# A change to a kernel

A Trainium2 kernel in raw Bass. Each change is traced through the code before it is run; then its result is given, and at the end why.

## The inputs

From the reference program:

~~~python
D_MODEL = 1024
BATCH = 1
SEQ = 256
DEPTH = 2
MEM_LEN = 256
BRANCH_WIDTH = D_MODEL // 2
N_BRANCH = 4
RWKV_HEAD_DIM = 64
RWKV_HEADS = BRANCH_WIDTH // RWKV_HEAD_DIM
RWKV_LORA = 64
RWKV_GN_EPS = 64e-5
MLA_NOPE = 64
MLA_ROPE = 32
MLA_V = 64
MLA_HEADS = BRANCH_WIDTH // MLA_V
MLA_Q_LORA = 3 * D_MODEL // 8
MLA_KV_LORA = D_MODEL // 4
ROPE_THETA = 10000.0
Q_BLOCK = 128
CONV_KERNEL = 31
XATTN_HEADS = 4
XATTN_HEAD_DIM = BRANCH_WIDTH // XATTN_HEADS
DEEPNORM_ALPHA = (2.0 * DEPTH) ** 0.25
DEEPNORM_BETA = (8.0 * DEPTH) ** -0.25
LN_EPS = 1e-5
RMS_EPS = 1e-6
MASK_VALUE = -1e30
RWKV_SHIFT_COLS = 3 * BRANCH_WIDTH + 2 * RWKV_LORA
SPLIT_SIZES = (
    RWKV_SHIFT_COLS, BRANCH_WIDTH,
    MLA_Q_LORA, MLA_KV_LORA, MLA_ROPE, BRANCH_WIDTH,
    2 * BRANCH_WIDTH, BRANCH_WIDTH,
    BRANCH_WIDTH, BRANCH_WIDTH,
    N_BRANCH * D_MODEL,
)
SPLIT_POINTS = tuple(int(s) for s in np.cumsum(SPLIT_SIZES)[:-1])
IN_COLS = int(sum(SPLIT_SIZES))
CTX_LEN = 256
def setup_inputs(seed=0):
    out = dict(first_inputs(seed))
    for name, value in second_inputs(seed + 1).items():
        if name != "x":
            out[name + "_2"] = value
    return out
def setup_inputs(seed=0):
    import zlib
    import numpy as np
    out = dict(_drawn_inputs(seed))
    spreads = {}
    factors = {'mem': 6.805,
     'b_gate': 8.0,
     'rwkv_w2': 8.0,
     'rwkv_a0': 8.0,
     'rwkv_a2': 2.935,
     'rwkv_k_k': 8.0,
     'rwkv_k_a': 8.0,
     'rwkv_lnx_g': 8.0,
     'rwkv_lnx_b': 8.0,
     'mla_q_norm': 8.0,
     'mla_w_uq': 4.362,
     'mla_kv_norm': 8.0,
     'mla_w_ukv': 3.08,
     'conv_b': 8.0,
     'conv_ln_g': 8.0,
     'conv_ln_b': 8.0,
     'xattn_w_mem_kv': 6.552,
     'b_mod_2': 2.957,
     'g_pre_2': 8.0,
     'g_post_2': 8.0,
     'na_rpb_2': 8.0,
     'swa_sink_2': 8.0}
    for name, (base, spread) in spreads.items():
        noise = np.random.default_rng([zlib.crc32(name.encode()), seed]).standard_normal(out[name].shape)
        drawn = base * np.exp(spread * noise) if base else spread * noise
        out[name] = __import__('jax').numpy.asarray(drawn.astype(out[name].dtype))
    for name, factor in factors.items():
        out[name] = (out[name] * factor).astype(out[name].dtype)
    return out
~~~

## The kernel

This version passes the check below. Parts that the changes do not touch are left out, as marked.

~~~python
import math
from contextlib import ExitStack
import numpy as np
import concourse.bass as bass
from concourse import mybir
F32 = mybir.dt.float32
F32R = mybir.dt.float32r
I32 = mybir.dt.int32
ALU = mybir.AluOpType
ACT = mybir.ActivationFunctionType
AX = mybir.AxisListType
P = 128
D = 1024
# ... lines 14 to 16 left out
DEPTH = 2
W = 512
KW = W // P
HEADS = 8
CHUNK = 64
# ... lines 22 to 36 left out
def stream_of_a_layer():
    def rows(w):
# ... lines 39 to 73 left out
    rows(4)
# ... lines 75 to 77 left out
    rows(5)
# ... lines 79 to 82 left out
    rows(6)
# ... lines 84 to 86 left out
    rows(7)
    columns_of(7)
    gate(0, 1)
    rows(8)
# ... lines 91 to 106 left out
for _name, _n in (("mu", 13), ("w0", 4), ("a0", 4), ("k_k", 4), ("k_a", 4), ("r_k", 4), ("lnx_g", 4),
                  ("lnx_b", 4), ("q_norm", 3), ("kv_norm", 2), ("conv_w", 4 * CONV_K), ("conv_b", 4),
                  ("conv_ln_g", 4), ("conv_ln_b", 4), ("b_gate", 32)):
    VEC1[_name] = _at
    _at += _n
# ... lines 112 to 119 stand in the diff
NCON = _at
def constants():
    c = np.zeros((P, NCON), np.float32)
    r = np.arange(P)[:, None]
    k = np.arange(P)[None, :]
    def put(name, a):
        c[:, CON[name]:CON[name] + a.shape[1]] = a
# ... lines 127 to 139 stand in the diff
    freq = (10000.0 ** (-np.arange(0, 32, 2, dtype=np.float32) / np.float32(32))).astype(np.float32)
    put("inv_freq", freq[np.arange(P) % 16][:, None])
    put("sum4", r % 32 == np.arange(2)[None, :])
    put("rope_sign", np.where(np.arange(P) % 32 < 16, -1.0, 1.0)[:, None])
# ... lines 144 to 157 left out
def first_model(nc, io, x_tok, mod, early, out=None):
    with ExitStack() as ctx:
# ... lines 160 to 183 left out
        bank = ctx.enter_context(nc.psum_tensor("m1_bank", [P, 8, 512], F32))
        def wk(at, n):
            return work[:, at * T:(at + n) * T]
        def units(at, n):
            return wk(at, n).rearrange("p (u t) -> p u t", t=T)
        def c(name, n=P):
            return con[:, CON[name]:CON[name] + n]
        def v(name, i=0, rows=slice(0, P)):
            return vec[rows, VEC1[name] + i:VEC1[name] + i + 1]
        def A(i):
            return bank[:, 2 + i, :]
        ident = c("ident")
# ... lines 196 to 198 left out
        prob = wk(0, 8)
        probT = wk(8, 8).rearrange("p (b q) -> p b q", q=P)
        qf, kf, vm = units(16, 8), units(24, 8), wk(32, 4).rearrange("p (i c) -> p i c", c=W)
# ... lines 202 to 205 left out
        kmT, vmem = units(56, 4), wk(60, 4).rearrange("p (i c) -> p i c", c=W)
# ... lines 207 to 212 left out
        AR = wk(49, 16).rearrange("p (g i s t) -> p g i s t", g=4, i=2, s=4)
        Bf, Kf = units(65, 4), units(69, 4)
        Btm = hT[:, 14:18, :].rearrange("p u t -> p (u t)").rearrange("p (i c) -> p i c", c=W)
        Ktm = hT[:, 18:22, :].rearrange("p u t -> p (u t)").rearrange("p (i c) -> p i c", c=W)
        Vtm = hT[:, 22:26, :].rearrange("p u t -> p (u t)").rearrange("p (i c) -> p i c", c=W)
        bv = hT[:, 26:30, :]
# ... lines 219 to 228 stand in the diff
        Y = hT[:, 44:48, :].rearrange("p u t -> p (u t)").rearrange("p (i c) -> p i c", c=W)
        Ysq = hT[:, 40:44, :].rearrange("p u t -> p (u t)")
        mg = hT[:, 0:8, :]
        def sgate(t):
            return hT[:, 8:12, :] if t % 2 == 0 else ext[:, 0:4, :]
        yln = hT[:, 12:20, :].rearrange("p u t -> p (u t)").rearrange("p (i c) -> p i c", c=D)
        s = {n: ctx.enter_context(nc.semaphore("m1_" + n)) for n in (
            "slot0 slot1 slot2 slot3 loaded c_in c_act mcol_ps vec_in half_in rows_in x_in out_st panel_used bank_free0 bank_free1 "
            "xT_ps xT_sb xT_split high_in split_in branches_read mem_in conv_h conv_pad conv_sg conv_acc mean_ps cen_in csq_in var_ps "
            "cstd_in cnorm conv_act conv_done lat_sq_in lat_ps lat_std lat_n_in q_ps k_ps v_ps q_sb rope_in v_sb kpe_in "
            "sc_ps sm_in exp_in p_in pt_ps pt_sb o_ps o_done ang_in trig_in mixed tanh_in wa_ps wa_in "
            "kk_in ksq_in knorm_ps knorm_in rwkv_f tm_ps tm_in rk_in bonus_ps prod_ps prod_in pow_ps0 pow_ps1 pow_dve0 pow_dve1 pow_act0 pow_act1 "
            "rv_ps rv_in mt_ps mt_in zt_ps zt_in y_ps y_in st_ps st_in ysq_in ystd_req ystd_in yn_in yt_ps yaff_in rw_done sig_in proj_ps merged "
            "wout_ps ln_var ln_std layer_done").split()}
        slot = [s["slot0"], s["slot1"], s["slot2"], s["slot3"]]
        pow_ps, pow_dve, pow_act = ([s[n + "0"], s[n + "1"]] for n in ("pow_ps", "pow_dve", "pow_act"))
        bank_free = [s["bank_free0"], s["bank_free1"]]
        dve_n, act_n = (8, 9), (6, 5)
# ... lines 247 to 278 left out
        def _(pe):
            mm = nc.tensor.matmul
            def transpose(out, in_):
                return nc.tensor.transpose(out, in_, ident)
            with pe.Fori(0, DEPTH) as l:
# ... lines 284 to 474 left out
                for half, rhs in ((0, rsq[0:64, 0, :]), (1, pm[64:128, M_L, :])):
                    rows = slice(half * 64, half * 64 + 64)
                    for k in range(KW):
                        last = mm(A(2 * half + k // 2)[:, (k % 2) * T:(k % 2 + 1) * T],
                                  lora[rows, k * P:(k + 1) * P], rhs, start=True, stop=True)
# ... lines 480 to 482 left out
                pe.wait_ge(s["ksq_in"], l + 1)
                for k in range(KW):
                    last = mm(A(4 + k // 2)[:, (k % 2) * T:(k % 2 + 1) * T], c("head_ones"), rsq[:, k, :],
                              start=True, stop=True)
                last.then_inc(s["knorm_ps"], 1)
# ... lines 488 to 496 left out
                pe.wait_ge(s["rwkv_f"], l + 1)
                for n, src in enumerate((Bf, Kf, pm[:, M_V:M_V + 4, :])):
                    if n == 2:
                        pe.wait_ge(s["tm_in"], 4 * l + 1)
                    for i in range(NT):
                        for k in range(KW):
                            last = transpose(A((2 * n) % 4 + i)[:, k * P:(k + 1) * P], src[:, k, i * P:(i + 1) * P])
                    last.then_inc(s["tm_ps"], 1)
                pe.wait_ge(s["tm_in"], 4 * l + 2)
                pe.wait_ge(s["rk_in"], l + 1)
                for k in range(KW):
                    last = mm(A(4 + k // 2)[:, (k % 2) * T:(k % 2 + 1) * T], c("head_ones"), rsq[:, k, :],
                              start=True, stop=True)
                last.then_inc(s["bonus_ps"], 1)
                for par in range(2):
                    r = slice(64 * par, 64 * par + 64)
                    at = CON["ident"] + 64 * par
                    for i in range(NT):
                        for g in range(4):
# ... lines 516 to 525 stand in the diff
                    k = 2 * l + i
                    pe.wait_ge(s["st_in"], 4 * l + 2 * i + 1)
                    if i:
                        pe.wait_ge(s["y_in"], 2 * l + i)
                    for g in range(4):
# ... lines 531 to 542 stand in the diff
                        elif g == 1:
                            mod_rows(7)
                        elif g == 3 and i == 0:
                            mod_rows(6)
                        elif g == 3:
                            mod_columns(7)
                    pe.wait_ge(s["prod_in"], k * 4 + 4)
                    for q in range(2):
# ... lines 551 to 558 stand in the diff
                        pe.wait_ge(pow_act[q], k * act_n[q] + 1)
                        if q:
                            pe.wait_ge(s["rv_in"], k + 1)
                        heads4(q, N2, U, 3 * q + 2)
                        heads4(q, NT2, N2, 3 * q)
                        heads4(q, N2, NT2, 3 * q + 1).then_inc(pow_ps[q], 1)
                    for q in range(2):
                        pe.wait_ge(pow_dve[q], k * dve_n[q] + 2)
                        pe.wait_ge(pow_act[q], k * act_n[q] + 2)
                        heads4(q, ND, U, 3 * q + 2)
                        heads4(q, NTD, ND, 3 * q).then_inc(pow_ps[q], 1)
                    for q in range(2):
                        pe.wait_ge(pow_dve[q], k * dve_n[q] + 3)
                        pe.wait_ge(pow_act[q], k * act_n[q] + 3)
                        heads4(q, N2, U, 3 * q + 2).then_inc(pow_ps[q], 1)
# ... lines 574 to 582 stand in the diff
                            heads4(q, Tr, G, 3 * q + 2).then_inc(pow_ps[q], 1)
# ... lines 584 to 591 stand in the diff
                    else:
                        gate(0, 1)
                    pe.wait_ge(pow_act[0], k * act_n[0] + 6)
                    pe.wait_ge(pow_dve[1], k * dve_n[1] + 9)
                    chunks = range(2 if i == 0 else 1)
                    for g in range(4):
                        for ch in chunks:
                            rows = slice(64 * ch, 64 * ch + 64)
                            last = mm(A(1 + ch)[:, g * P:(g + 1) * P], UA[rows, g * P:(g + 1) * P],
                                      Btm[rows, i, g * P:(g + 1) * P], start=True, stop=True)
# ... lines 602 to 609 stand in the diff
                        for h in range(HEADS):
                            at = slice(h * 64, (h + 1) * 64)
                            out_ = A(4 + ch)[64 * (h % 2):64 * (h % 2) + 64, (h // 2) * 64:(h // 2 + 1) * 64]
                            mm(out_, Btm[rows, i, at], UV[rows, at], start=h < 2, stop=False, skip_group_check=True)
# ... lines 614 to 621 stand in the diff
                    for ch in range(2):
                        n1 = 2 * i + ch
                        rows = slice(64 * ch, 64 * ch + 64)
                        pe.wait_ge(s["st_in"], 4 * l + n1 + 1)
                        if n1 < 3:
                            for g in range(4):
                                mm(A(4 + ch)[:, g * 64:(g + 1) * 64], MT[:, ch, g, :], S[:, n1 % 2, g, :],
                                   start=False, stop=False, skip_group_check=True)
                            mm(A(4 + ch)[:, 0:T], ident, S[:, n1 % 2, :, :].rearrange("p g v -> p (g v)"),
                               start=False, stop=True, skip_group_check=True).then_inc(s["st_ps"], 1)
                        if ch == 0:
                            pe.wait_ge(s["zt_in"], k + 1)
                        for h in range(HEADS):
                            last = mm(A(3)[rows, h * 64:(h + 1) * 64], AR[:, h // 2, i, 2 + h % 2, rows], S[:, n1 % 2, h // 2, :],
                                      start=False, stop=True, skip_group_check=True)
                    last.then_inc(s["y_ps"], 1)
                    if i == 0:
                        mod_columns(6)
# ... lines 640 to 663 left out
        def _(act):
            a_ = nc.scalar.activation
            act.sem_inc(bank_free[0], 1)
            act.sem_inc(bank_free[1], 1)
# ... lines 668 to 672 left out
            with act.Fori(0, DEPTH) as l:
                def used(name):
                    act.wait_ge(s["panel_used"], l * PANELS1 + PANEL[name] + 1)
                def mod_rows(w):
                    for v in range(2 * w, 2 * w + 2):
                        used(("mod", 2 * v + 1))
                        b = USE[("row", v)][0]
                        a_(mrow[:, (v % 2) * 512:(v % 2 + 1) * 512], bank[:, b, :], ACT.Copy).then_inc(bank_free[b], 1)
                def mod_columns(w):
                    act.wait_ge(s["mcol_ps"], l * PAIRS + w + 1)
                    b = USE[("col", w)][0]
                    a_(mod[:, bass.ds(l * 144 + 16 * w, 16)], bank[:, b, 0:16], ACT.Copy).then_inc(bank_free[b], 1)
                def gate(q, p):
# ... lines 686 to 694 left out
                    if p == 1:
                        act.drain()
                        act.sem_inc(s["sig_in"], 1)
                def high(c_):
                    n = PANEL[("in", c_)]
                    act.wait_ge(slot[n % RING], (l * (PANELS1 // RING) + n // RING + 1) * 16)
                    a_(ws[:, c_ % 3, 0, :], ring[:, n % RING, :], ACT.Copy).then_inc(s["high_in"], 1)
                for n in range(2):
                    used(("mem", n))
                    a_(kmT[:, 2 * n:2 * n + 2, :], bank[:, n, :].rearrange("p (u t) -> p u t", t=T),
                       ACT.Copy).then_inc(bank_free[n], 1)
# ... lines 706 to 710 left out
                for n in range(4):
                    act.wait_ge(s["xT_ps"], 8 * l + n + 1)
                    i, q = n // 2, n % 2
                    a_(xT[:, 4 * q:4 * q + 4, i * P:(i + 1) * P],
                       A(n).rearrange("p (k t) -> p k t", t=P), ACT.Copy).then_inc(s["xT_sb"], 1)
                used(("mem", 3))
                for n in range(2):
                    a_(vmem[:, n, :], bank[:, n, :], ACT.Copy).then_inc(bank_free[n], 1)
                act.wait_ge(s["vec_in"], 32 * (l + 1))
                for n in range(24):
# ... lines 721 to 723 left out
                    a_(hT[:, 2 * n:2 * n + 2, :], bank[:, n % 2, :].rearrange("p (u t) -> p u t", t=T),
                       ACT.Copy if n < 16 else ACT.Silu).then_inc(bank_free[n % 2], 1)
# ... lines 726 to 743 left out
                for n in range(4):
                    act.wait_ge(s["xT_ps"], 8 * l + 4 + n + 1)
                    i, q = n // 2, n % 2
                    a_(xF[:, 4 * q:4 * q + 4, i * P:(i + 1) * P],
                       A(2 + n).rearrange("p (k t) -> p k t", t=P), ACT.Copy).then_inc(s["xT_sb"], 1)
# ... lines 749 to 767 left out
                for a in range(4):
# ... lines 769 to 771 left out
                    for h in range(nh):
                        src = prob[:, h * T:(h + 1) * T] if a < 2 else A(h // 2)[:, (h % 2) * T:(h % 2 + 1) * T]
# ... lines 774 to 786 left out
                    for b in range(nh // 2):
                        last = a_(probT[:, 4 * b:4 * b + 4, :], A(b).rearrange("p (b q) -> p b q", q=P), ACT.Copy)
# ... lines 789 to 801 left out
                act.wait_ge(s["kk_in"], l + 1)
                a_(rsq, kk, ACT.Square).then_inc(s["ksq_in"], 1)
                gate(3, 1)
                act.wait_ge(s["knorm_ps"], l + 1)
                for j in range(2):
                    last = a_(rsq[:, 2 * j:2 * j + 2, :], A(4 + j).rearrange("p (u t) -> p u t", t=T), ACT.Sqrt)
                last.then_inc(s["knorm_in"], 1)
# ... lines 809 to 815 left out
                for n, dst in enumerate((Btm, Ktm, Vtm)):
                    act.wait_ge(s["tm_ps"], 4 * l + n + 1)
                    for i in range(NT):
                        last = a_(dst[:, i, :], A((2 * n) % 4 + i), ACT.Copy)
                    last.then_inc(s["tm_in"], 1)
                act.wait_ge(s["tm_ps"], 4 * l + 4)
# ... lines 822 to 829 stand in the diff
                    if i == 0:
                        gate(7, 1)
                    else:
# ... lines 833 to 848 stand in the diff
                        mod_columns(7)
# ... lines 850 to 856 stand in the diff
                    act.wait_ge(s["y_ps"], k + 1)
                    a_(Y[:, i, :], A(3), ACT.Copy).then_inc(s["y_in"], 1)
                    if i == 0:
# ... lines 860 to 878 left out
        def _(dve):
# ... lines 880 to 885 left out
            dve.sem_inc(s["layer_done"], 1)
# ... lines 887 to 906 left out
            dve.sem_inc(s["ang_in"], 1)
# ... lines 908 to 911 left out
            def over_heads(x, n):
                return x.unsqueeze(1).broadcast_to([x.shape[0], n, x.shape[-1]])
            with dve.Fori(0, DEPTH) as l:
# ... lines 915 to 920 left out
                def merge(q):
# ... lines 922 to 925 left out
                    for j in range(2):
                        to = mg[:, u0 + 2 * j:u0 + 2 * j + 2, :] if t < 2 else sgate(t)[:, 2 * j:2 * j + 2, :]
# ... lines 928 to 933 left out
                    dve.sem_inc(s["merged"], 1)
# ... lines 935 to 956 left out
                dve.sem_inc(s["conv_acc"], 1)
# ... lines 958 to 976 left out
                V.tensor_tensor(conv, conv, over_heads(padded[:, 1, 0:T], KW), ALU.mult).then_inc(s["cnorm"], 1)
# ... lines 978 to 984 left out
                V.tensor_copy(kf[lo, :, :], over_heads(kpe_tmp[lo, 0, :], HEADS)).then_inc(s["kpe_in"], 1)
                for n in range(2):
                    dve.wait_ge(s["q_ps"], 2 * l + n + 1)
                    for j in range(2):
                        b = A(1 + 2 * n + j)
                        hs = slice(4 * n + 2 * j, 4 * n + 2 * j + 2)
# ... lines 991 to 995 left out
                    hs = slice(4 * n, 4 * n + 4)
                    V.tensor_tensor(qf[lo, hs, :], qf[lo, hs, :], rope_tmp[lo, hs, :], ALU.add).then_inc(s["rope_in"], 1)
                dve.wait_ge(s["conv_act"], l + 1)
                V.tensor_tensor(brT[:, 8:12, :], conv, hT[:, U_GC:U_GC + 4, :], ALU.mult).then_inc(s["conv_done"], 1)
                for a in range(4):
# ... lines 1001 to 1003 left out
                    if a < 2:
# ... lines 1005 to 1009 left out
                        V.tensor_reduce(small[:, 0:8], p3, AX.X, ALU.max, negate=True).then_inc(s["sm_in"], 1)
# ... lines 1011 to 1038 left out
                last.then_inc(s["kk_in"], 1)
# ... lines 1040 to 1058 left out
                dve.wait_ge(s["knorm_in"], l + 1)
# ... lines 1060 to 1075 left out
                V.tensor_tensor(Pn.rearrange("p g (c t) -> p (g c) t", t=CHUNK), cum.rearrange("p g (c t) -> p (g c) t", t=CHUNK),
                                over_heads(c("scan", CHUNK), 16), ALU.mult)
# ... lines 1078 to 1086 left out
                V.memset(Pp[:, :, :].rearrange("p g (c t) -> p g c t", t=CHUNK)[:, :, :, 0:1], 1.0)
                dve.drain()
                V.tensor_tensor(Kf, k2, Pn, ALU.mult)
                V.tensor_tensor(Pn, sa, Pn, ALU.mult)
                dve.drain()
                V.tensor_tensor(Bf, kk, Pn, ALU.mult)
                for half in range(2):
                    rows = slice(64 * half, 64 * half + 64)
                    V.scalar_tensor_tensor(AR[rows, :, :, half, :].rearrange("p g i t -> p (g i) t"),
                                           kk[rows, :, :].rearrange("p g (i t) -> p (g i) t", t=P), -1.0,
                                           Pp[rows, :, :].rearrange("p g (i t) -> p (g i) t", t=P), ALU.mult, ALU.mult)
                    V.tensor_tensor(AR[rows, :, :, 2 + half, :].rearrange("p g i t -> p (g i) t"),
                                    pm[rows, M_R:M_R + 4, :].rearrange("p g (i t) -> p (g i) t", t=P),
                                    Pi[rows, :, :].rearrange("p g (i t) -> p (g i) t", t=P), ALU.mult)
                Pend = small[:, 96:112].rearrange("p (g c) -> p g c", g=4)
                V.tensor_copy(Pend, Pi[:, :, :].rearrange("p g (c t) -> p g c t", t=CHUNK)[:, :, :, CHUNK - 1])
                V.memset(S[:, 0, :, :], 0.0)
                dve.drain()
                dve.sem_inc(s["rwkv_f"], 1)
# ... lines 1106 to 1108 left out
                dve.sem_inc(s["rk_in"], 1)
                merge(6)
                dve.wait_ge(s["bonus_ps"], l + 1)
                for j in range(2):
                    V.tensor_tensor(bv[:, 2 * j:2 * j + 2, :], A(4 + j).rearrange("p (u t) -> p u t", t=T),
                                    pm[:, M_V + 2 * j:M_V + 2 * j + 2, :], ALU.mult)
                dve.drain()
                dve.wait_ge(s["tm_in"], 4 * l + 3)
# ... lines 1117 to 1154 stand in the diff
                    if i == 0:
                        merge(7)
                    dve.wait_ge(s["mt_ps"], k + 1)
                    for ch in range(2 if i == 0 else 1):
                        last = V.tensor_tensor(MT[:, ch, :, :], four(A(1 + ch)), over_heads(c("head_ones"), 4), ALU.mult)
                    last.then_inc(s["mt_in"], 1)
                    dve.wait_ge(s["zt_ps"], k + 1)
                    for par in range(2):
                        rows = slice(64 * par, 64 * par + 64)
                        last = V.tensor_tensor(AR[rows, :, i, 2 + par, :], four(A(0)[rows, :]), AR[rows, :, i, 2 + par, :], ALU.add)
                    last.then_inc(s["zt_in"], 1)
                    for ch in range(2):
                        n1 = 2 * i + ch
                        if n1 < 3:
                            dve.wait_ge(s["st_ps"], 3 * l + n1 + 1)
                            V.tensor_tensor(S[:, (n1 + 1) % 2, :, :], A(4 + ch)[:, 0:T].rearrange("p (g v) -> p g v", g=4),
                                            Pend[:, :, n1:n1 + 1].broadcast_to([P, 4, 64]), ALU.mult).then_inc(s["st_in"], 1)
                dve.wait_ge(s["y_in"], 2 * l + 2)
                Y3 = Y[:, :, :].rearrange("p i (h c) -> p (i h) c", c=64)
                V.tensor_reduce(small[:, 32:48], Y3, AX.X, ALU.add)
# ... lines 1175 to 1177 left out
                V.tensor_tensor(Y3, Y3, small[:, 32:48].unsqueeze(2).broadcast_to([P, 16, 64]), ALU.subtract).then_inc(s["ystd_req"], 1)
                dve.wait_ge(s["ysq_in"], l + 1)
                V.tensor_reduce(small[:, 32:48], Ysq.rearrange("p (h c) -> p h c", c=64), AX.X, ALU.add).then_inc(s["ystd_req"], 1)
# ... lines 1181 to 1184 left out
                V.tensor_tensor(Y3, Y3, small[:, 48:64].unsqueeze(2).broadcast_to([P, 16, 64]), ALU.mult).then_inc(s["yn_in"], 1)
# ... lines 1186 to 1190 left out
                dve.sem_inc(s["rw_done"], 1)
# ... lines 1192 to 1210 left out
                dve.sem_inc(s["ln_var"], 1)
# ... lines 1212 to 1227 left out
                dve.sem_inc(s["layer_done"], 1)
                dve.sem_inc(s["x_in"], 1)
# ... lines 1230 to 1240 left out
def layout_first(inp):
# ... lines 1242 to 1244 left out
    rows = np.zeros((DEPTH, 2 * D), np.float32)
    splits = np.cumsum([1664, 512, 384, 256, 32, 512, 1024, 512, 512, 512])
    for l in range(DEPTH):
# ... lines 1248 to 1250 left out
        put = panels[l * PANELS1:(l + 1) * PANELS1]
# ... lines 1252 to 1287 left out
        rows[l] = np.concatenate([inp["ln_g"][l], inp["ln_b"][l]])
# ... lines 1289 to 1301 left out
HS = 4
HD = 64
PANELS2 = 80
AT_W1A, AT_W2A, AT_IN, AT_V, AT_OUT, AT_W1B, AT_W2B = 0, 22, 33, 41, 43, 47, 69
F_AQ, F_BQ, F_BQS, F_FU, F_BKS, F_AK, F_BK = 0, 3, 6, 9, 11, 12, 15
CON2 = {}
_at = 0
for _name, _n in (("ident", 128), ("ones", 128), ("cos", 256), ("sin", 256), ("dft_d", 256), ("dft_c", 512),
                  ("dft_s", 512), ("window", 512), ("columns", 512)):
# ... lines 1311 to 1315 left out
def constants_second():
    c = np.zeros((P, NCON2), np.float32)
    def put(name, a):
        c[:, CON2[name]:CON2[name] + a.shape[1]] = a
# ... lines 1320 to 1329 left out
    same = (p[:, None] // HD == p[None, :] // HD)
# ... lines 1331 to 1334 left out
    both = lambda a: a.reshape(NT, P, T).transpose(1, 0, 2).reshape(P, NT * T)
# ... lines 1336 to 1342 left out
def second_model(nc, io, x_tok, mod, early, out):
    with ExitStack() as ctx:
# ... lines 1345 to 1354 left out
        rows = sb("rows", [P, 2, D])
        bias = sb("bias", [P, NT, 6, T])
        aT_low = sb("aT_low", [P, KD, T2], F32R)
        with ExitStack() as attention:
            prob = attention.enter_context(nc.sbuf_tensor("m2_prob", [P, 3, 2 * T2], F32))
        hs = sb("hs", [P, HS, 2, T2], F32R)
# ... lines 1361 to 1365 left out
        bank = ctx.enter_context(nc.psum_tensor("m2_bank", [P, 8, 512], F32))
# ... lines 1367 to 1373 left out
        def c(name, n=P, at=0):
            return con[:, CON2[name] + at:CON2[name] + at + n]
        def tok(i):
            return x_tok[:, i, :] if i < NT else ctx_tok[:, i - NT, :]
        ident = early["con"][:, CON["ident"]:CON["ident"] + P]
# ... lines 1379 to 1504 left out
        def _(pe):
# ... lines 1506 to 1642 left out
            for l in range(DEPTH):
# ... lines 1644 to 1684 left out
                def scores(n):
                    _, i, g = ITEMS[n]
                    q0, k0, step = (F_AQ, F_AK, 1) if g < 3 else (F_BQ, F_BK, 0)
# ... lines 1688 to 1769 left out
        def _(act):
# ... lines 1771 to 1787 left out
            def scaled(e, i):
                act.wait_ge(s["rn_in"], IN_TILES[e] + i + 1)
                a_(y[:, i, :], tok(i), ACT.Copy, scale=small[:, 4 + i:5 + i]).then_inc(s["xn_in"], 1)
            def high(e, st, j0):
# ... lines 1792 to 1800 left out
                for j in (j0 + 1, j0):
                    if j == j0:
                        act.wait_ge(s["op_in"], 2 * base + j0 // 2 + 1)
                    a_(aT[:, 2 * j:2 * j + 2, st * T:(st + 1) * T], bank[:, 4 * st + j, :].rearrange("p (k t) -> p k t", t=T),
                       ACT.Copy).then_inc(s["aT_in"], 1)
# ... lines 1806 to 1841 left out
            def feed_forward(l, sub, e, f, tiles):
# ... lines 1843 to 1847 left out
                def high_hidden(u, g):
                    a_(hs[:, u % HS, 0, 0:tiles * P], hidT[:, bass.ds(g * 2 + u, 1), 0:tiles * P]
                       .rearrange("p o t -> p (o t)"), ACT.Copy).then_inc(s["hs_in"], 1)
# ... lines 1851 to 1875 left out
            for l in range(DEPTH):
# ... lines 1877 to 1891 left out
                def value_rows(i):
# ... lines 1893 to 1896 left out
                    a_(v_tok[:, i, :], bank[:, 4 + i, :], ACT.Copy).then_inc(s["v_in"], 1)
# ... lines 1898 to 1914 left out
                def copy_transposes(n):
                    nk = 4 if ITEMS[n][1] < NT else 2
                    act.wait_ge(s["pt_ps"], n + 1)
                    a_(probT[:, n % 2, :, :].rearrange("p (h b) q -> p h b q", h=2)[:, :, 0:nk, :],
                       bank[:, 4:6, 0:nk * P].rearrange("p h (b q) -> p h b q", q=P), ACT.Copy).then_inc(s["pt_sb"], 1)
                def high_out(n):
                    _, i, g = ITEMS[n]
                    act.wait_ge(s["o_ps"], n + 1)
                    a_(aT[:, g, i * P:(i + 1) * P], bank[:, 6 + n % 2, 0:P], ACT.Copy).then_inc(s["o_high"], 1)
# ... lines 1924 to 1947 left out
        def _(dve):
# ... lines 1949 to 1951 left out
            dve.sem_inc(s["h_free"], 2)
# ... lines 1953 to 1968 left out
            dve.sem_inc(s["mods_in"], 1)
# ... lines 1970 to 1980 left out
            def residual(e, i):
                halves = lambda x: x.rearrange("p (h c) -> p h c", h=2)
# ... lines 1983 to 1989 left out
                V.tensor_tensor(halves(tok(i)), halves(tok(i)), out, ALU.add).then_inc(s["x_new"], 1)
            def normed(e, i):
                dve.wait_ge(s["sd_in"], IN_TILES[e] + i + 1)
                inverse(small[:, 4 + i:5 + i], small[:, i:i + 1])
                dve.sem_inc(s["rn_in"], 1)
# ... lines 1995 to 2085 left out
                    V.tensor_tensor(bias[:, i, :, :], bias[:, i, :, :], bc(c("columns", T, i * T), 6), ALU.add)
# ... lines 2087 to 2155 left out
def layout_second(inp):
# ... lines 2157 to 2159 left out
    for l in range(DEPTH):
        put = panels[l * PANELS2:(l + 1) * PANELS2]
# ... lines 2162 to 2185 left out
def program(nc, io, out):
    with ExitStack() as ctx:
        x_tok = ctx.enter_context(nc.sbuf_tensor("x_tok", [P, NT, D], F32))
        mod = ctx.enter_context(nc.sbuf_tensor("mod", [P, DEPTH * 9 * KD * 2], F32))
        early = {"vec": ctx.enter_context(nc.sbuf_tensor("m2_vec", [P, NVEC2], F32)),
                 "con": ctx.enter_context(nc.sbuf_tensor("m1_con", [P, NCON], F32)),
# ... lines 2192 to 2195 left out
def kernel(**inputs):
    import concourse.bacc as bacc
    from concourse.bass_utils import run_bass_kernel_spmd
    inputs = {name: np.asarray(a) for name, a in inputs.items()}
# ... lines 2200 to 2208 left out
~~~

## The check

Each version is built for the chip and then run in the instruction-level simulator with its race detector on. The run must end, and the outputs must be finite and agree with the reference within bounds. A version can fail by a data race, a semaphore race, a deadlock, NaN or inf, wrong values, a read of memory that it has not written, or a refusal by the build. The simulator fills memory that was never written with NaN and refuses most reads of bytes that still belong to an earlier tile.

## Change 1, to the kernel above

~~~diff
--- before.py
+++ after.py
@@ -112,8 +112,8 @@
 NVEC1 = _at
 CON = {}
 _at = 0
-for _name, _n in (("ident", 128), ("ones", 128), ("head_ones", 128), ("diag16_T", 128), ("lower_T", 128),
-                  ("lower_incl_T", 128), ("diag16", 128), ("off16", 128), ("off32", 128), ("scan", 64),
+for _name, _n in (("ident", 128), ("ones", 128), ("head_ones", 128), ("diag16_T", 64), ("lower_T", 64),
+                  ("lower_incl_T", 64), ("diag16", 64), ("off16", 64), ("off32", 64), ("ident64", 64), ("scan", 64),
                   ("causal", 512), ("inv_freq", 1), ("rope_sign", 1), ("sum4", 2)):
     CON[_name] = _at
     _at += _n
@@ -127,13 +127,14 @@
     put("ident", r == k)
     put("ones", np.ones((P, P)))
     put("head_ones", r // 64 == k // 64)
-    same = r // CHUNK == k // CHUNK
-    put("lower_T", same & (k > r))
-    put("lower_incl_T", same & (k >= r))
-    put("diag16", (r // 16 == k // 16) & (r > k))
-    put("diag16_T", (r // 16 == k // 16) & (k > r))
-    put("off16", (r // 32 == k // 32) & (r // 16 > k // 16))
-    put("off32", same & (r // 32 > k // 32))
+    r64, k64 = r % CHUNK, np.arange(CHUNK)[None, :]
+    put("lower_T", k64 > r64)
+    put("lower_incl_T", k64 >= r64)
+    put("diag16", (r64 // 16 == k64 // 16) & (r64 > k64))
+    put("diag16_T", (r64 // 16 == k64 // 16) & (k64 > r64))
+    put("off16", (r64 // 32 == k64 // 32) & (r64 // 16 > k64 // 16))
+    put("off32", r64 // 32 > k64 // 32)
+    put("ident64", r64 == k64)
     put("scan", np.broadcast_to(np.arange(CHUNK)[None, :] != 0, (P, CHUNK)))
     keys = np.arange(T)[None, :]
     put("causal", np.concatenate([np.where(keys <= r + P * i, 0.0, -1e30) for i in range(NT)], axis=1))
@@ -219,10 +220,10 @@
         S = hT[:, 30:32, :].rearrange("p n (g v) -> p n g v", g=4)
         X = hT[:, 36:44, :].rearrange("p u t -> p (u t)").rearrange("p (i h s c) -> p i h s c", i=NT, h=HEADS, s=2)
         def mat(at):
-            return wk(at, 4).rearrange("p (h t) -> p h t", h=HEADS)
+            return wk(at, 2).rearrange("p (h t) -> p h t", h=HEADS)
         ND, E1, E2, NTD, MKT, QbT, QkT, U, Tr, N2, NT2, G = (mat(4 * i) for i in range(12))
         def mats(at, n, step=1):
-            return wk(at * 4, (n - 1) * step * 4 + 4).rearrange("p (m h t) -> p m h t", h=HEADS, t=P)[:, ::step, :, :]
+            return wk(at * 4, (n - 1) * step * 4 + 4).rearrange("p (m x h t) -> p m x h t", x=2, h=HEADS, t=CHUNK)[:, ::step, 0, :, :]
         UX = wk(32, 4).rearrange("p (s h c) -> p s h c", s=2, h=HEADS)
         UA, UV = wk(32, 2), wk(34, 2)
         MT = wk(36, 4).rearrange("p (c g k) -> p c g k", c=2, g=4)
@@ -516,10 +517,12 @@
                             last = nc.tensor.transpose(A(2 + par)[:, (4 * i + g) * 64:(4 * i + g + 1) * 64],
                                                        AR[r, g, i, par, :], con[r, at:at + 64])
                 last.then_inc(s["tm_ps"], 1)
+                halves = (slice(0, CHUNK), slice(CHUNK, P))
                 def heads4(q, lhsT, rhs, b):
                     for h in range(4 * q, 4 * q + 4):
-                        last = mm(A(b)[:, (h % 4) * P:(h % 4 + 1) * P], lhsT[:, h, :], rhs[:, h, :],
-                                  start=True, stop=True)
+                        for r in halves:
+                            last = mm(A(b)[r, (h % 4) * CHUNK:(h % 4 + 1) * CHUNK], lhsT[r, h, :], rhs[r, h, :],
+                                      start=True, stop=True)
                     return last
                 pe.wait_ge(s["tm_in"], 4 * l + 4)
                 for i in range(NT):
@@ -531,12 +534,14 @@
                         if g >= 2:
                             pe.wait_ge(s["prod_in"], k * 4 + g - 1)
                         b = 3 * (g % 2)
-                        rhs = AR[:, g, i, :, :].rearrange("p s t -> p (s t)")
-                        mm(A(b), Bf[:, g, i * P:(i + 1) * P], rhs, start=True, stop=True)
-                        mm(A(b + 1), Kf[:, g, i * P:(i + 1) * P], rhs, start=True, stop=True)
+                        for x, src in ((0, Bf), (1, Kf)):
+                            for r in halves:
+                                mm(A(b + x)[r, 0:4 * CHUNK].rearrange("p (s t) -> p s t", s=4),
+                                   src[:, g, i * P + r.start:i * P + r.stop], AR[:, g, i, :, r], start=True, stop=True)
                         for par in range(2):
-                            last = mm(A(b + 2)[:, par * P:(par + 1) * P], AR[:, g, i, par, :],
-                                      Bf[:, g, i * P:(i + 1) * P], start=True, stop=True)
+                            for r in halves:
+                                last = mm(A(b + 2)[r, par * CHUNK:(par + 1) * CHUNK], AR[:, g, i, par, r],
+                                          Bf[:, g, i * P + r.start:i * P + r.stop], start=True, stop=True)
                         last.then_inc(s["prod_ps"], 1)
                         if g == 1 and i == 0:
                             gate(7, 1)
@@ -551,8 +556,9 @@
                         heads4(q, NTD, ND, 3 * q)
                         heads4(q, ND, NTD, 3 * q + 1).then_inc(pow_ps[q], 1)
                     for h in range(HEADS):
-                        last = mm(A(5)[:, h * 64:(h + 1) * 64], MKT[:, h, :], Vtm[:, i, h * 64:(h + 1) * 64],
-                                  start=True, stop=True)
+                        for r in halves:
+                            last = mm(A(5)[r, h * 64:(h + 1) * 64], MKT[r, h, :], Vtm[r, i, h * 64:(h + 1) * 64],
+                                      start=True, stop=True)
                     last.then_inc(s["rv_ps"], 1)
                     for q in range(2):
                         pe.wait_ge(pow_dve[q], k * dve_n[q] + 1)
@@ -574,9 +580,12 @@
                     for level, E in enumerate((E1, E2)):
                         for q in range(2):
                             pe.wait_ge(pow_dve[q], k * dve_n[q] + 4 + 2 * level)
+                            heads4(q, E, U, 3 * q + 1)
                             for h in range(4 * q, 4 * q + 4):
-                                transpose(A(3 * q)[:, (h % 4) * P:(h % 4 + 1) * P], U[:, h, :])
-                            heads4(q, E, U, 3 * q + 1).then_inc(pow_ps[q], 1)
+                                for r in halves:
+                                    last = mm(A(3 * q)[r, (h % 4) * CHUNK:(h % 4 + 1) * CHUNK], U[r, h, :], c("ident64", CHUNK)[r, :],
+                                              start=True, stop=True)
+                            last.then_inc(pow_ps[q], 1)
                         for q in range(2):
                             pe.wait_ge(pow_dve[q], k * dve_n[q] + 5 + 2 * level)
                             pe.wait_ge(pow_act[q], k * act_n[q] + 4 + level)
@@ -584,8 +593,9 @@
                     for q in range(2):
                         pe.wait_ge(pow_dve[q], k * dve_n[q] + 8)
                         for h in range(4 * q, 4 * q + 4):
-                            last = mm(A(3 * q)[:, (h % 4) * P:(h % 4 + 1) * P], U[:, h, :],
-                                      X[:, i, h, :, :].rearrange("p s c -> p (s c)"), start=True, stop=True)
+                            for r in halves:
+                                last = mm(A(3 * q)[r, (h % 4) * P:(h % 4 + 1) * P], U[r, h, :],
+                                          X[r, i, h, :, :].rearrange("p s c -> p (s c)"), start=True, stop=True)
                         last.then_inc(pow_ps[q], 1)
                     if i == 0:
                         branch(7)
@@ -602,8 +612,9 @@
                     last.then_inc(s["mt_ps"], 1)
                     for h in range(HEADS):
                         at = slice(h * 64, (h + 1) * 64)
-                        last = mm(A(0)[64 * (h % 2):64 * (h % 2) + 64, (h // 2) * P:(h // 2 + 1) * P], UA[:, at], QbT[:, h, :],
-                                  start=True, stop=True)
+                        for r in halves:
+                            last = mm(A(0)[64 * (h % 2):64 * (h % 2) + 64, (h // 2) * P + r.start:(h // 2) * P + r.stop],
+                                      UA[r, at], QbT[r, h, :], start=True, stop=True)
                     last.then_inc(s["zt_ps"], 1)
                     for ch in chunks:
                         rows = slice(64 * ch, 64 * ch + 64)
@@ -614,8 +625,9 @@
                             mm(out_, Ktm[rows, i, at], Vtm[rows, i, at], start=False, stop=False, skip_group_check=True)
                     for h in range(HEADS):
                         at = slice(h * 64, (h + 1) * 64)
-                        mm(A(3)[:, at], QkT[:, h, :], Vtm[:, i, at], start=h == 0, stop=False, skip_group_check=True)
-                        mm(A(3)[:, at], QbT[:, h, :], UV[:, at], start=False, stop=False, skip_group_check=True)
+                        for r in halves:
+                            mm(A(3)[r, at], QkT[r, h, :], Vtm[r, i, at], start=h == 0, stop=False, skip_group_check=True)
+                            mm(A(3)[r, at], QbT[r, h, :], UV[r, at], start=False, stop=False, skip_group_check=True)
                     if i == 0:
                         gate(0, 0)
                     pe.wait_ge(s["mt_in"], k + 1)
@@ -822,8 +834,8 @@
                 for par in range(2):
                     last = a_(X[:, :, par::2, 0, :], A(2 + par).rearrange("p (i g c) -> p i g c", i=NT, g=4), ACT.Copy)
                 last.then_inc(s["tm_in"], 1)
-                def four(x):
-                    return x.rearrange("p (h t) -> p h t", t=P)
+                def blocks4(x):
+                    return x[:, 0:4 * CHUNK].rearrange("p (h t) -> p h t", t=CHUNK)
                 for i in range(NT):
                     k = 2 * l + i
                     hs = [slice(4 * q, 4 * q + 4) for q in range(2)]
@@ -833,16 +845,16 @@
                         mod_rows(7)
                     for q in range(2):
                         act.wait_ge(pow_ps[q], k * 9 + 1)
-                        a_(NT2[:, hs[q], :], four(A(3 * q + 1)), ACT.Copy).then_inc(pow_act[q], 1)
+                        a_(NT2[:, hs[q], :], blocks4(A(3 * q + 1)), ACT.Copy).then_inc(pow_act[q], 1)
                     act.wait_ge(s["rv_ps"], k + 1)
                     a_(X[:, i, :, 1, :], A(5).rearrange("p (h c) -> p h c", c=64), ACT.Copy).then_inc(s["rv_in"], 1)
                     for q in range(2):
                         act.wait_ge(pow_ps[q], k * 9 + 2)
-                        a_(mats(0, 2, 3)[:, :, hs[q], :], bank[:, 2 + 3 * q:4 + 3 * q, :].rearrange("p b (h t) -> p b h t", t=P),
+                        a_(mats(0, 2, 3)[:, :, hs[q], :], bank[:, 2 + 3 * q:4 + 3 * q, 0:4 * CHUNK].rearrange("p b (h t) -> p b h t", t=CHUNK),
                            ACT.Copy).then_inc(pow_act[q], 1)
                     for q in range(2):
                         act.wait_ge(pow_ps[q], k * 9 + 3)
-                        a_(N2[:, hs[q], :], four(A(3 * q)), ACT.Copy).then_inc(pow_act[q], 1)
+                        a_(N2[:, hs[q], :], blocks4(A(3 * q)), ACT.Copy).then_inc(pow_act[q], 1)
                     if i == 0:
                         mod_rows(6)
                     else:
@@ -850,7 +862,7 @@
                     for level in range(2):
                         for q in range(2):
                             act.wait_ge(pow_ps[q], k * 9 + 5 + 2 * level)
-                            a_(Tr[:, hs[q], :], four(A(3 * q)), ACT.Copy).then_inc(pow_act[q], 1)
+                            a_(Tr[:, hs[q], :], blocks4(A(3 * q)), ACT.Copy).then_inc(pow_act[q], 1)
                     act.wait_ge(pow_ps[0], k * 9 + 9)
                     a_(UX[:, :, 0:4, :], A(0).rearrange("p (h s c) -> p s h c", h=4, s=2), ACT.Copy).then_inc(pow_act[0], 1)
                     gate(0, i)
@@ -1117,38 +1129,40 @@
                 dve.sem_inc(s["st_in"], 1)
                 def four(x):
                     return x.rearrange("p (h t) -> p h t", t=P)
+                def blocks4(x):
+                    return x[:, 0:4 * CHUNK].rearrange("p (h t) -> p h t", t=CHUNK)
                 for i in range(NT):
                     for g in range(4):
                         dve.wait_ge(s["prod_ps"], (2 * l + i) * 4 + g + 1)
                         b = 3 * (g % 2)
                         hs = slice(2 * g, 2 * g + 2)
                         def masked(at, n, src, m):
-                            V.tensor_tensor(mats(at, n)[:, :, hs, :], src.broadcast_to([P, n, 2, P]),
-                                            c(m[0], len(m) * P).rearrange("p (m t) -> p m t", t=P).unsqueeze(2).broadcast_to([P, n, 2, P]),
-                                            ALU.mult)
-                        pair = bank[:, 2 + b:4 + b, :].rearrange("p b (s h t) -> p b s h t", s=2, h=2)
+                            V.tensor_tensor(mats(at, n)[:, :, hs, :], src.broadcast_to([P, n, 2, CHUNK]),
+                                            c(m[0], len(m) * CHUNK).rearrange("p (m t) -> p m t", t=CHUNK).unsqueeze(2)
+                                            .broadcast_to([P, n, 2, CHUNK]), ALU.mult)
+                        pair = bank[:, 2 + b:4 + b, 0:4 * CHUNK].rearrange("p b (s h t) -> p b s h t", s=2, h=2)
                         masked(3, 2, pair[:, :, 0, :, :], ("diag16_T", "lower_T"))
                         masked(5, 2, pair[:, :, 1, :, :], ("lower_incl_T",))
-                        masked(0, 3, A(b + 2)[:, 0:256].rearrange("p (m h t) -> p m h t", m=1, h=2), ("diag16", "off16", "off32"))
+                        masked(0, 3, A(b + 2)[:, 0:2 * CHUNK].rearrange("p (m h t) -> p m h t", m=1, h=2), ("diag16", "off16", "off32"))
                         dve.drain()
-                        V.tensor_tensor(U[:, hs, :], NTD[:, hs, :], over_heads(ident, 2), ALU.add).then_inc(s["prod_in"], 1)
+                        V.tensor_tensor(U[:, hs, :], NTD[:, hs, :], over_heads(c("ident64", CHUNK), 2), ALU.add).then_inc(s["prod_in"], 1)
                     k = 2 * l + i
                     hs = [slice(4 * q, 4 * q + 4) for q in range(2)]
                     def add_u(step):
                         for q in range(2):
                             dve.wait_ge(pow_ps[q], k * 9 + step)
-                            V.tensor_tensor(U[:, hs[q], :], four(A(3 * q + 2)), U[:, hs[q], :], ALU.add)\
+                            V.tensor_tensor(U[:, hs[q], :], blocks4(A(3 * q + 2)), U[:, hs[q], :], ALU.add)\
                                 .then_inc(pow_dve[q], 1)
                     for q in range(2):
                         dve.wait_ge(pow_ps[q], k * 9 + 1)
-                        V.tensor_copy(N2[:, hs[q], :], four(A(3 * q))).then_inc(pow_dve[q], 1)
+                        V.tensor_copy(N2[:, hs[q], :], blocks4(A(3 * q))).then_inc(pow_dve[q], 1)
                     add_u(2)
                     add_u(3)
                     add_u(4)
                     for level in range(2):
                         for q in range(2):
                             dve.wait_ge(pow_ps[q], k * 9 + 5 + 2 * level)
-                            V.tensor_copy(G[:, hs[q], :], four(A(3 * q + 1))).then_inc(pow_dve[q], 1)
+                            V.tensor_copy(G[:, hs[q], :], blocks4(A(3 * q + 1))).then_inc(pow_dve[q], 1)
                         add_u(6 + 2 * level)
                     dve.wait_ge(pow_ps[1], k * 9 + 9)
                     V.tensor_copy(UX[:, :, 4:8, :], A(3).rearrange("p (h s c) -> p s h c", h=4, s=2)).then_inc(pow_dve[1], 1)
~~~

### Trace

1. The hunks, in order.
 - CON: six masks shrink from 128 to 64 columns, and `ident64` is added.
 - `constants`: masks are built from `r % 64` against 64 columns.
 - `mat` and `mats`: each matrix fills the first 512 of its 1024 columns.
 - `heads4`: each head becomes two 64-row products.
 - Products of Bf, Kf and AR: 64 output rows at a time into A(b), A(b+1), A(b+2).
 - `rv`: A(5) in halves.
 - Levels: the transpose becomes a product with `ident64`, issued after the E product.
 - U times X: A(3q) in halves.
 - `zt`: A(0) in halves of the contraction.
 - Y: A(3) in halves.
 - ACT and DVE: `blocks4` replaces `four` for the 64-wide matrices.

2. Constants. For r = 70, k64 = 10, `r64` = 6, so `lower_T` gives 10 > 6, which the old mask gave at k = 74. `off32` drops `same`, which is implied inside a 64 block. The old six masks took 768 columns; the new six plus `ident64` take 448. `("diag16_T", "lower_T")` is read as `c(m[0], 128)`, and the two are adjacent in the new list. `("diag16", "off16", "off32")` is read over 192 columns, also adjacent. The bytes of `ident64` come from `put("ident64", r64 == k64)`, whose shape is [128, 64]. These close.

3. Addresses. T is 256. `mat(4*i)` covers 512 columns from 1024*i. `mats(3, 2)` covers 2048 columns from 3072, viewed as m=2, x=2, h=8, t=64, and takes x=0: 3072 and 4096, which are NTD and MKT. `mats(5, 2)` gives QbT and QkT. `mats(0, 3)` gives ND, E1, E2. `mats(0, 2, 3)` covers 4096 columns, takes m=0 and m=3, and so names ND and NTD. Does any reader touch the unwritten x=1 half? Readers go through `mat` names only, and UX and MT are whole-region views written by their own copies. No such reader is printed.

4. Products, g = 0, b = 0. `A(0)[r, 0:256]` receives Bf columns of chunk r as lhsT [128, 64], with rhs `AR[:, 0, i, :, r]` [128, 4, 64], N = 256. Both chunks are written, so all 128 partitions and columns 0:256 of banks A(0) and A(1) hold data. DVE reads `bank[:, 2:4, 0:256]` as s=2, h=2, t=64, which matches. A(2) holds par 0 in 0:64 and par 1 in 64:128, and DVE reads 0:128. For g = 3, b = 3, the same holds in A(3) to A(5). The contraction covers 128 rows, so these use no partial row tile. The increment rides on the last product, after the others in queue order; the Trainium skill's TensorE page says that MATMULs start and complete in program order.

5. `heads4`, h = 0. r = 0:64 reads SBUF rows 0:64 and writes PSUM partitions 0:64; r = 64:128 reads rows 64:128 and writes 64:128. Do two row tiles meet in one bank? They share a bank but write different quadrants (0 and 1 against 2 and 3). The PSUM page of the Trainium skill measures the error from two row tiles in one bank × quadrant, while its quoted vendor text bars row tiles from one bank altogether. By the measured rule this pattern is clean. `rv` and U times X have the same diagonal form. Consumer columns agree: 4*64 through `blocks4`, and 512 for A(5) and A(0), A(3).

6. Levels. `heads4(q, E, U, 3 * q + 1)` comes first, then the products `U[r, h, :]` with `ident64` rows r give the transpose of U in A(3q). The final `last` is the last identity product, so `pow_ps[q]` counts once as before. ACT reads A(3q) and DVE A(3q+1) after step 5 + 2*level. The step counts 5 and 7 and the total of 9 per k do not move. DVE writes U only after waiting for the following step, past both reads. This closes.

7. `zt`. For h = 0 the output rows are `64 * (h % 2)` = 0:64 for both halves:
 - r = 0:64: `UA[0:64, 0:64]`, `QbT[0:64, 0, :]`, output A(0)[0:64, 0:64].
 - r = 64:128: `UA[64:128, 0:64]`, `QbT[64:128, 0, :]`, output A(0)[0:64, 64:128].
The arithmetic is right, because QbT was block diagonal and each block's columns depend on its own chunk only. The columns are disjoint. The row tiles are not the same: the first product runs on array rows 0 to 63, the second on rows 64 to 127, and both write bank A(0), quadrants 0 and 1.

8. Is anything placed between those two writes? The loop issues them back to back, with no wait and no drain. The next trip, h = 1, puts both halves into quadrants 2 and 3 of the same bank. For h = 2 the columns are 128:192 and 192:256 in quadrants 0 and 1. For h = 7, they are 384:448 and 448:512 in quadrants 2 and 3. Each trip has the pair. Program order does not excuse it: the TensorE page describes tiles on different row groups as running concurrently, and the PSUM page reports a collision for two row tiles in one bank × quadrant, with error 1004 at four or more fp32 columns. Here each product has 64 columns.

9. Does unchanged code use such a pair? The `lora` products put half 0 in A(0) and A(1), half 1 in A(2) and A(3). The AR transposes put par in A(2 + par). `mt` uses A(1 + ch), and the state products use A(4 + ch). Each gives its row tile its own bank. The old `zt` contracted over all 128 rows. So the pair in step 7 is new.

10. Y. `start=h == 0` now runs once per half. r = 0:64 clears quadrants 0 and 1 of A(3), r = 64:128 clears 2 and 3, so neither clears the other's bits. Within one half all writes have the same row tile. The later additions into A(3)[rows] contract over 128 rows and accumulate on set bits. The second product of h = 0 has start False and adds. This closes.

11. ACT and DVE. `four` remains in the DVE code for MT and for `four(A(0)[rows, :])`, whose 512 columns `zt` fills completely. `NTD + ident64` broadcast over 2 heads is [128, 2, 64] on each side. All new operands are fp32 in SBUF or PSUM, with at most one PSUM input per DVE instruction. Partition starts are 0 or 64.

12. Weighing. Values, counters and spaces agree, and no unwritten read is printed. What stands is the `zt` pair: two row tiles writing the same quadrants of bank A(0) with nothing between, met first at l = 0, i = 0. The forecast is a PSUM bank conflict; the remaining doubt is whether the detector follows row tiles within one engine, in which case finite right values would come out.

Verdict before the run: it fails with a data race (chance of passing: 36 in 100).

### Result

The version failed with a data race.

~~~text
PsumBankConflict: PSUM bank conflict (core 0): PE WRITE(m1_bank) and the earlier PE WRITE(m1_bank) both use PSUM bank 2, partitions 0-31, and nothing orders them: the earlier instruction is PE instruction #2210 and engine PE is only synchronized with PE instructions through #2185. PSUM collision: two Tensor Engine matmuls from different row tiles (stationary operands at SBUF partitions 0 and 64, tiling mode 64x64) write the same PSUM bank quadrant (partitions 0-63 and 0-63) without ordering. The PE array runs different row tiles of one tiling mode concurrently; on trn2 this is NRT error 1004 (PSUM_COLLISION) at 4 or more fp32 columns per matmul and silently wrong sums at 1-2 columns.
Prior Instruction I-2995 :  PE Matmult out=[dt.float32@m1_bank_set+1024:[[4096, 64], [1, 64]]] in=[dt.float32@m1_work_set+5120:[[18688, 64], [1, 64]], dt.float32@m1_work_set+8192:[[18688, 64], [1, 64]]] start_tensor_calc=True stop_tensor_calc=True tile_size=(64, 64) tile_position=(0, 0) 
Current Instruction I-2996 :  PE Matmult out=[dt.float32@m1_bank_set+1088:[[4096, 64], [1, 64]]] in=[dt.float32@m1_work_set+1201152:[[18688, 64], [1, 64]], dt.float32@m1_work_set+1204224:[[18688, 64], [1, 64]]] start_tensor_calc=True stop_tensor_calc=True tile_size=(64, 64) tile_position=(64, 0) 
~~~

## Trying a fix

Steps 7 and 8 found it. Instructions I-2995 and I-2996 are the `zt` pair of h = 0: row tiles 0 and 64, both writing partitions 0-63 of bank 2, which is `A(0)`. A repair must complete one row tile's products before the other's start.

~~~diff
--- before.py
+++ after.py
@@ -611,10 +611,12 @@
                                       Btm[rows, i, g * P:(g + 1) * P], start=True, stop=True)
                     last.then_inc(s["mt_ps"], 1)
-                    for h in range(HEADS):
-                        at = slice(h * 64, (h + 1) * 64)
-                        for r in halves:
+                    for n, r in enumerate(halves):
+                        if n:
+                            pe.wait_ge(s["zt_ps"], 2 * k + 1)
+                        for h in range(HEADS):
+                            at = slice(h * 64, (h + 1) * 64)
                             last = mm(A(0)[64 * (h % 2):64 * (h % 2) + 64, (h // 2) * P + r.start:(h // 2) * P + r.stop],
                                       UA[r, at], QbT[r, h, :], start=True, stop=True)
-                    last.then_inc(s["zt_ps"], 1)
+                        last.then_inc(s["zt_ps"], 1)
                     for ch in chunks:
                         rows = slice(64 * ch, 64 * ch + 64)
@@ -1173,5 +1175,5 @@
                         last = V.tensor_tensor(MT[:, ch, :, :], four(A(1 + ch)), over_heads(c("head_ones"), 4), ALU.mult)
                     last.then_inc(s["mt_in"], 1)
-                    dve.wait_ge(s["zt_ps"], k + 1)
+                    dve.wait_ge(s["zt_ps"], 2 * k + 2)
                     for par in range(2):
                         rows = slice(64 * par, 64 * par + 64)
~~~

All row-0 products now complete before the row-64 products start, and `zt_ps` rises twice per k. The second rise follows PE's own wait; the next k's first rise follows PE's wait on `zt_in`, after DVE's wait. Bits cleared by `start=True` leave finished columns intact. The risks are a left-out reader of `zt_ps` and a later fault that the first hid; the printed later writes keep row tiles apart, so a pass is likely. Chance of passing: 85 in 100.

The patched version passed the check.

The passing run confirms the `zt_ps` wait and its new counts; the patched version was not run on a chip. This cures the fault: the row-64 products start after the row-0 products complete. It gives up the overlap of the two halves. "A repair must complete one row tile's products before the other's start" is too narrow: where a bank is free, a separate bank for each row tile would also do, with DVE reading each half's columns from its own bank. The halves fill disjoint columns, so nothing has to be summed across the banks.

## Why change 1 failed

The Trainium skill's PSUM page and the message give the rule: different row tiles of one tiling mode must not write one bank × quadrant unordered, even at disjoint columns. Before the change each `zt` product contracted over all 128 rows of `UA`, so no second row tile existed. A chip would be harmed: the PSUM page measured error 1004 at four or more columns, and these products have 64. This kernel on a chip: not run.

The trace in hindsight. The forecast was right. Steps 7 and 8 decided it. A clause in step 12 is worded backwards: finite right values would have come out if the detector did not follow row tiles within one engine. The result settles that doubt: it does follow them. The diagonal form of step 5, one row tile per quadrant within a shared bank, stays in the patched version, in `heads4` and the Y products among others, so the checker accepts it; on a chip it is not run. Step 9 compared banks within each group, but left open reuse of a bank by another row tile in a later group. "l = 0, i = 0" in step 12 is likely but not confirmed: the message prints no loop trip.

To carry over. When a contraction over 128 rows is split into 64-row products, compare for each pair of one tiling mode the stationary start partition with the output bank and quadrant: different row tiles need different quadrants, different banks, or a wait or an explicit drain between them, even where the columns are disjoint. Different quadrants satisfied this checker; the vendor text cited in step 5 is stricter and bars different row tiles from one bank at the same time.
